# A change to a kernel

A Trainium2 kernel in Tile. Each change is traced through the code before it is run; then its result is given, and at the end why.

## The inputs

From the reference program:

~~~python
D_MODEL = 2048
BATCH = 1
SEQ = 512
DEPTH = 1
N_MIXERS = 4
D_FF = 4 * D_MODEL
NORM_EPS = 1e-6
FNET_GROUPS = 8
FNET_GC = D_MODEL // FNET_GROUPS
CONV_WIDTH = 31
GRID_W = 64
NA_HEADS = 16
NA_HEAD_DIM = D_MODEL // NA_HEADS
NA_WIN_H = 8
NA_WIN_W = 16
NA_QCOLS = 16
NA_KBAND = 2 * NA_WIN_W
S5_GC = 16
S5_GROUPS = D_MODEL // S5_GC
S5_STATE = 64
kernel_name = "hybrid_fnet_conformer_natten_s5_encoder"
~~~

The reference program's inputs, by name, type and shape:

~~~text
x: float32 [1, 512, 2048]
mix_norm: float32 [1, 2048]
fnet_w: float32 [1, 2048, 2048]
fnet_b: float32 [1, 2048]
conv_w_in: float32 [0, 2048, 4096]
conv_b_in: float32 [0, 4096]
conv_w_dw: float32 [0, 31, 2048]
conv_b_dw: float32 [0, 2048]
conv_ln_g: float32 [0, 2048]
conv_ln_b: float32 [0, 2048]
conv_w_out: float32 [0, 2048, 2048]
conv_b_out: float32 [0, 2048]
na_w_qkv: float32 [0, 2048, 6144]
na_q_gain: float32 [0, 128]
na_k_gain: float32 [0, 128]
na_rpb: float32 [0, 16, 15, 31]
na_w_o: float32 [0, 2048, 2048]
s5_w_in: float32 [0, 2048, 2048]
s5_a_re: float32 [0, 2, 128, 64]
s5_a_im: float32 [0, 2, 128, 64]
s5_log_dt: float32 [0, 2, 128]
s5_b_re: float32 [0, 2, 128, 64, 16]
s5_b_im: float32 [0, 2, 128, 64, 16]
s5_c_re: float32 [0, 2, 128, 16, 64]
s5_c_im: float32 [0, 2, 128, 16, 64]
s5_d: float32 [0, 128, 16]
s5_w_glu: float32 [0, 2048, 4096]
mlp_norm: float32 [1, 2048]
mlp_w1: float32 [1, 2048, 8192]
mlp_w2: float32 [1, 8192, 2048]
~~~

## The kernel

This version passes the check below.

~~~python
from contextlib import ExitStack
import numpy as np
import concourse.bass as bass
import concourse.tile as tile
from concourse import mybir
from concourse._compat import with_exitstack
F32 = mybir.dt.float32
F32R = mybir.dt.float32r
AF = mybir.ActivationFunctionType
ALU = mybir.AluOpType
P = 128
S = 512
D = 2048
DFF = 8192
G = 8
GC = D // G
EPS = 1e-6
NP = 258
NQ = 256
NT = P + 2 + P
NF = D // P
NE = 8
ZR = 40
AHEAD = 2
WARM = 10
WL0_AFTER = 11
FOLDS = (4, 5, 6, 7)
LOWS = (9, 9)
START = "zxc"
ADDED = (0, 1, 2)
SUM_AT = 5
HIGH0 = (6, 7)
SPLIT_WX = 11
EARLY = (0, 1)
BEGIN = 2
X_COLS = 3
X_SPLIT = 5
HIGH1 = 2
LOW1 = (3, 3)
PACE = 2
SQ_MID = 12
RAW_V = (0, 2, 4)
ORDERED = (mybir.EngineType.PE, mybir.EngineType.Activation, mybir.EngineType.DVE, mybir.EngineType.Pool)
ORTHO = 1.0 / float(np.sqrt(S * GC))
_A = np.arange(128)
_B = np.r_[128, 255:128:-1]
_GROUPS = np.arange(G)[:, None] * GC
_COLS = (_GROUPS[:, :, None] + np.stack([_A, _B])[None]).ravel()
_HALF = np.arange(128)
_FIRST = np.r_[_HALF, 128, 256 - _HALF[1:]]
_ORDER = np.r_[_FIRST, S - _FIRST[1:], 256]
_C1 = [("cc", P + 1), ("ss", P - 1)]
_C2 = [("tab", 4 * NT), ("zq", 1), ("sx", 1)]
_C3 = [("ex", G * P), ("ones", P)]
def _offsets(parts):
    off, at = {}, 0
    for name, n in parts:
        off[name] = at
        at += n
    return off, at
def _constants():
    c = np.arange(P)
    odd = (c % 2).astype(np.float64)
    cc = np.cos(2 * np.pi * ((c[:, None] * c[None, :]) % GC) / GC)
    cc[0] = 1 - odd
    cc[:, 0] = 1 - odd
    ss = np.sin(2 * np.pi * ((c[:, None] * c[None, :]) % GC) / GC)
    c1 = [cc, odd[:, None], ss[:, 1:]]
    kp = np.r_[_HALF, 128, 0]
    kq = np.r_[128, _HALF[1:]]
    tabs = []
    for t in range(4):
        n = _ORDER.reshape(2, P, 2)[t // 2, :, t % 2, None]
        tabs += [np.cos(2 * np.pi * ((n * kp) % S) / S) * ORTHO, np.sin(2 * np.pi * ((n * kq) % S) / S) * ORTHO]
    zq = np.ones((P, 1))
    zq[0] = 0.0
    sx = np.where((np.arange(P)[:, None] % 16) < G, 1.0, -1.0)
    c2 = [*tabs, zq, sx]
    ex = np.zeros((P, G, P))
    for g in range(G):
        ex[g, g] = odd
        ex[32 + g, g] = odd
    c3 = [ex.reshape(P, G * P), np.ones((P, P))]
    return [np.concatenate(v, 1).astype(np.float32) for v in ([np.eye(P)], c1, c2, c3)]
@with_exitstack
def fnet_mlp_kernel(ctx: ExitStack, tc, xt, xz, g2t, bt, wl, wx, w1, w2, c0, c1, c2, c3, out):
    nc = tc.nc
    small = ctx.enter_context(tc.tile_pool(name="small", bufs=1))
    wraw = ctx.enter_context(tc.tile_pool(name="wraw", bufs=3))
    wspl = ctx.enter_context(tc.tile_pool(name="wspl", bufs=2))
    tmp = ctx.enter_context(tc.tile_pool(name="tmp", bufs=2))
    ps = ctx.enter_context(tc.tile_pool(name="ps", bufs=8, space=bass.MemoryType.PSUM))
    keep = ctx.enter_context(tc.tile_pool(name="keep", bufs=1))
    def f32(t):
        return t.bitcast(F32)
    def bank():
        return ps.tile([P, 512], F32, name="ps")
    def load_w(src):
        raw = wraw.tile([P, D], F32, name="raw", tag="raw")
        nc.sync.dma_start(out=raw, in_=src)
        return raw
    def w_tiles():
        hi = wspl.tile([P, D], F32R, name="w_hi", tag="w_hi")
        lo = wspl.tile([P, D], F32R, name="w_lo", tag="w_lo")
        return hi, lo
    def split_w(raw, hi=None, lo=None):
        if hi is None:
            hi, lo = w_tiles()
        nc.scalar.copy(out=hi, in_=raw)
        nc.vector.tensor_tensor(out=lo, in0=raw, in1=f32(hi), op=ALU.subtract)
        return hi, lo
    def mm3(out_ps, l_hi, l_lo, r_hi, r_lo, start, stop):
        nc.tensor.matmul(out_ps, l_hi, r_hi, start=start, stop=False)
        nc.tensor.matmul(out_ps, l_hi, r_lo, start=False, stop=False)
        nc.tensor.matmul(out_ps, l_lo, r_hi, start=False, stop=stop)
    def rsqrt(v, r, y, t):
        nc.scalar.activation(out=t, in_=v, func=AF.Sqrt)
        nc.vector.reciprocal(out=y, in_=t)
        nc.vector.tensor_tensor(out=t, in0=y, in1=y, op=ALU.mult)
        nc.vector.tensor_tensor(out=t, in0=t, in1=v, op=ALU.mult)
        nc.vector.tensor_scalar(out=t, in0=t, scalar1=-0.5, scalar2=1.5, op0=ALU.mult, op1=ALU.add)
        nc.vector.tensor_tensor(out=r, in0=y, in1=t, op=ALU.mult)
        return r
    def in_program_order(first):
        info = mybir.DependencyInfo(mybir.DependencyClass.NoSync, mybir.DependencyReason.DATA)
        ahead = {}
        for ins in nc.cur_bb.bb.instructions[first:]:
            if ins.engine in ORDERED:
                if ins.engine in ahead:
                    tc.add_manual_dep(ins, ahead[ins.engine], info, reason="program order")
                ahead[ins.engine] = ins.name
    start = len(nc.cur_bb.bb.instructions)
    warm = small.tile([P, 1], F32, name="warm")
    nc.vector.memset(warm, 1.0)
    nc.scalar.activation(out=warm, in_=warm, func=AF.Sqrt)
    idle = small.tile([P, P], F32, name="idle")
    nc.vector.memset(idle, 0.0)
    idle_ps = bank()
    for _ in range(WARM):
        nc.tensor.matmul(idle_ps[:, :P], idle, idle, start=True, stop=True)
    c0_sb = small.tile([P, P + NF], F32, name="c0_sb")
    g2_sb = small.tile([P, NF], F32, name="g2_sb")
    b_sb = small.tile([P, NF], F32, name="b_sb")
    ones_r = small.tile([P, P], F32R, name="ones_r")
    pq = tc.alloc_tile_pool(name="pq", bufs=1, side="right")
    p_hi = [pq.tile([P, NP], F32R, name=f"p_hi{g}") for g in range(G)]
    p_lo = [pq.tile([P, NP], F32R, name=f"p_lo{g}") for g in range(G)]
    q_hi = [pq.tile([P, NQ], F32R, name=f"q_hi{g}") for g in range(G)]
    q_lo = [pq.tile([P, NQ], F32R, name=f"q_lo{g}") for g in range(G)]
    xs = pq.tile([P, NP], F32R, name="xs")
    wxs = pq.tile([P, D], F32R, name="wxs")
    ph = tc.alloc_tile_pool(name="ph", bufs=1, side="right")
    ph2 = tc.alloc_tile_pool(name="ph2", bufs=2, side="right")
    o1, n1 = _offsets(_C1)
    o2, n2 = _offsets(_C2)
    o3, n3 = _offsets(_C3)
    ident, g1_sb = c0_sb[:, :P], c0_sb[:, P:]
    c1_sb = ph.tile([P, n1], F32, name="c1_sb")
    c2_sb = ph.tile([P, n2], F32, name="c2_sb")
    ex_r = ph.tile([P, G * P], F32R, name="ex_r")
    x1 = [keep.tile([P, S], F32, name=f"x1_{f}") for f in range(NF)]
    xz_sb = ph.tile([P, 2 * S + 2], F32, name="xz_sb")
    z8 = ph.tile([P, S], F32R, name="z8")
    wx_raw = ph.tile([P, 256], F32, name="wx_raw")
    wx_hi = ph.tile([P, 256], F32R, name="wx_hi")
    wx_lo = ph.tile([P, 256], F32R, name="wx_lo")
    early_raw = []
    nc.sync.dma_start(out=c0_sb, in_=c0)
    nc.scalar.dma_start(out=x1[1], in_=xt[P:2 * P, :])
    for what in START:
        if what == "x":
            nc.sync.dma_start(out=x1[0], in_=xt[0:P, :])
        elif what == "z":
            nc.scalar.dma_start(out=xz_sb[0:ZR], in_=xz)
        elif what == "c":
            nc.sync.dma_start(out=c1_sb, in_=c1)
    for f in range(2, NF):
        nc.sync.dma_start(out=x1[f], in_=xt[f * P:(f + 1) * P, :])
        if f == WL0_AFTER:
            early_raw.append(load_w(wl[0]))
    nc.vector.memset(f32(ex_r), 0.0)
    nc.vector.memset(f32(z8), 0.0)
    nc.gpsimd.memset(f32(wxs), 0.0)
    nc.gpsimd.dma_start(out=ex_r[0:ZR], in_=c3[0:ZR, o3["ex"]:o3["ex"] + G * P])
    for t in [*p_hi, *p_lo, xs]:
        nc.gpsimd.memset(f32(t)[:, 257:NP], 0.0)
    nc.sync.dma_start(out=c2_sb, in_=c2)
    nc.sync.dma_start(out=wx_raw, in_=wx.rearrange("r (b c) -> (r b) c", b=8))
    early_raw.append(load_w(wl[1]))
    ccx = c1_sb[:, o1["cc"]:o1["cc"] + P + 1]
    ssx = c1_sb[:, o1["ss"]:o1["ss"] + P - 1]
    tab = c2_sb[:, o2["tab"]:o2["tab"] + 4 * NT]
    zq = c2_sb[:, o2["zq"]:o2["zq"] + 1]
    sx = c2_sb[:, o2["sx"]:o2["sx"] + 1]
    def chunk(v, t):
        return v.rearrange("p (h k q) -> p h q k", h=2, q=2)[:, t // 2, t % 2]
    H = D // 2
    raw = ph.tile([P, G, 4, 256], F32, name="raw")
    ms = ph.tile([P, 4, G], F32, name="ms")
    ones = ph.tile([P, 2], F32, name="ones")
    nc.vector.memset(ones, 1.0)
    nc.vector.memset(ms, 0.0)
    quads = [wspl.tile([P, D], F32, name=f"sq{i}", tag=("w_hi", "w_lo")[i]) for i in range(2)]
    added = [quads[i // 4][:, i % 4 * S:(i % 4 + 1) * S] for i in range(8)]
    def add_squares(g):
        if g in ADDED:
            i = 2 * ADDED.index(g)
            for k in (0, 1):
                if i + k:
                    nc.vector.tensor_tensor(out=added[0], in0=added[0], in1=added[i + k], op=ALU.add)
    def square_sums():
        vp = bank()[:, :8]
        for t in range(4):
            nc.tensor.matmul(vp[:, 2 * t:2 * t + 2], chunk(added[0], t), ones, start=True, stop=True)
        nc.vector.tensor_copy(out=ms[:, :, ADDED[0]], in_=vp.rearrange("p (t k) -> p t k", k=2)[:, :, 0])
    def transposes(g):
        if g in ADDED:
            return None
        tp = [bank(), bank()]
        for i in range(2):
            for t in range(4):
                o = (t % 2) * 256 + i * P
                nc.tensor.transpose(out=tp[t // 2][:, o:o + P], in_=chunk(x1[2 * g + i], t), identity=ident)
        return tp
    def squares(g, tp):
        if g in ADDED:
            i = 2 * ADDED.index(g)
            for k in (0, 1):
                nc.scalar.activation(out=added[i + k], in_=x1[2 * g + k], func=AF.Square)
            return
        for t in range(4):
            v = tp[t // 2][:, t % 2 * 256:t % 2 * 256 + 256]
            nc.scalar.activation(out=v, in_=v, func=AF.Square, accum_out=ms[:, t, g:g + 1])
    def fold_channels(g):
        xa, xb = x1[2 * g], x1[2 * g + 1]
        s = ph2.tile([P, S], F32, name="s", tag="s")
        ee = ph2.tile([P, S], F32, name="ee")
        oo = ph2.tile([P, S], F32, name="oo")
        ga = g1_sb[:, 2 * g:2 * g + 1]
        nc.scalar.mul(out=s, in_=xb, mul=g1_sb[:, 2 * g + 1:2 * g + 2])
        nc.vector.scalar_tensor_tensor(out=oo, in0=xa, scalar=ga, in1=s, op0=ALU.mult, op1=ALU.subtract)
        zeros = zero_rows() if g == 0 else iter([])
        next(zeros, None)
        nc.vector.scalar_tensor_tensor(out=ee, in0=xa, scalar=ga, in1=s, op0=ALU.mult, op1=ALU.add)
        next(zeros, None)
        return ee, oo
    def zero_rows():
        z0, z1 = xz_sb[0:ZR, 0:S], xz_sb[0:ZR, S:2 * S]
        nc.scalar.mul(out=z1, in_=z1, mul=xz_sb[0:ZR, 2 * S + 1:2 * S + 2])
        nc.vector.scalar_tensor_tensor(
            out=z0, in0=z0, scalar=xz_sb[0:ZR, 2 * S:2 * S + 1], in1=z1, op0=ALU.mult, op1=ALU.subtract
        )
        yield
        nc.scalar.copy(out=z8[0:ZR], in_=z0)
        nc.vector.tensor_tensor(out=z8[32:ZR], in0=z0[32:ZR], in1=f32(z8)[32:ZR], op=ALU.subtract)
        yield
    def channel_dft(g, ee, oo):
        banks = [bank(), bank()]
        for t in range(4):
            o = (t % 2) * 256 + P + 1
            nc.tensor.matmul(banks[t // 2][:, o:o + P - 1], chunk(oo, t), ssx, start=True, stop=True)
        yield
        for t in range(4):
            o = (t % 2) * 256
            pb = banks[t // 2]
            nc.tensor.matmul(pb[:, o:o + P + 1], chunk(ee, t), ccx, start=True, stop=False)
            nc.tensor.matmul(pb[:, o:o + P], chunk(z8, t), ex_r[:, g * P:(g + 1) * P], start=False, stop=True)
        yield banks
    def keep_raw(g, banks):
        for h in range(2):
            copy = nc.vector.tensor_copy if h == 0 and g in RAW_V else nc.scalar.copy
            copy(out=raw[:, g, 2 * h:2 * h + 2], in_=banks[h].rearrange("p (t k) -> p t k", t=2))
    def split_wx():
        nc.scalar.copy(out=wx_hi, in_=wx_raw)
        nc.vector.tensor_tensor(out=wx_lo, in0=wx_raw, in1=f32(wx_hi), op=ALU.subtract)
        for o, part in ((0, wx_hi), (32, wx_hi), (64, wx_lo)):
            nc.gpsimd.dma_start(out=wxs[o:o + 2 * G].rearrange("r (b c) -> r b c", b=8), in_=part)
    def scale_tables():
        mv = ph.tile([P, 4], F32, name="mv")
        nc.vector.reduce_sum(out=mv, in_=ms, axis=mybir.AxisListType.X)
        nc.vector.tensor_scalar(out=mv, in0=mv, scalar1=1.0 / D, scalar2=EPS, op0=ALU.mult, op1=ALU.add)
        r1 = rsqrt(mv, *(ph.tile([P, 4], F32, name=f"{v}1") for v in ("r", "y", "t")))
        for t in (1, 0, 2, 3):
            ts = tab[:, t * NT:(t + 1) * NT]
            if t % 3:
                nc.vector.tensor_scalar(out=ts, in0=ts, scalar1=r1[:, t:t + 1], scalar2=None, op0=ALU.mult)
            else:
                nc.scalar.mul(out=ts, in_=ts, mul=r1[:, t:t + 1])
    def parity_products(lhs, lo, width):
        bk = bank()
        outs = bk[:, 0:width], bk[:, width:2 * width]
        for odd in (1, 0):
            for t in (odd, 3 - odd):
                nc.tensor.matmul(outs[odd], lhs(t), tab[:, t * NT + lo:t * NT + lo + width], start=t < 2, stop=t >= 2)
        return outs
    def cos_columns(even, odd, tag="ee"):
        full = ph2.tile([P, NP], F32, name="full", tag=tag)
        nc.vector.tensor_tensor(out=full[:, 0:P], in0=even[:, 0:P], in1=odd[:, 0:P], op=ALU.add)
        nc.vector.tensor_tensor(out=full[:, P + 1:256], in0=even[:, 1:P], in1=odd[:, 1:P], op=ALU.subtract)
        nc.vector.tensor_tensor(
            out=full[:, P:257:P], in0=even[:, P:P + 2], in1=odd[:, P:P + 2], op=ALU.subtract
        )
        return full[:, :257]
    def sin_columns(even, odd):
        full = ph2.tile([P, NP], F32, name="full", tag="oo")
        nc.vector.tensor_tensor(out=full[:, 0:P], in0=odd, in1=even, op=ALU.add)
        nc.vector.tensor_tensor(out=full[:, P:256], in0=odd, in1=even, op=ALU.subtract)
        return full[:, :256]
    def odd_columns(odd_ps):
        odd = ph2.tile([P, P + 2], F32, name="odd", tag="odd", bufs=4)[:, :odd_ps.shape[1]]
        nc.scalar.copy(out=odd, in_=odd_ps)
        return odd
    def position_dft(g):
        cp = parity_products(lambda t: raw[:, g, t, 0:P], 0, P + 2)
        sp = parity_products(lambda t: raw[:, g, t, P:], P + 2, P)
        return cp, sp
    def position_columns(cp, sp):
        c_odd, s_odd = odd_columns(cp[1]), odd_columns(sp[1])
        return cos_columns(cp[0], c_odd), sin_columns(sp[0], s_odd)
    def position_split(g, fp, fq):
        nc.scalar.copy(out=p_hi[g][:, :257], in_=fp)
        nc.scalar.mul(out=q_hi[g], in_=fq, mul=zq)
        nc.vector.tensor_tensor(out=p_lo[g][:, :257], in0=fp, in1=f32(p_hi[g])[:, :257], op=ALU.subtract)
        nc.vector.scalar_tensor_tensor(out=q_lo[g], in0=fq, scalar=zq, in1=f32(q_hi[g]), op0=ALU.mult, op1=ALU.subtract)
    def fold_parts(raw_w):
        fw = tmp.tile([P, H], F32, name="fold", tag="tmp")
        nc.vector.tensor_tensor(out=fw, in0=raw_w[:, :H], in1=raw_w[:, H:], op=ALU.add)
        yield
        nc.vector.tensor_tensor(out=raw_w[:, :H], in0=raw_w[:, :H], in1=raw_w[:, H:], op=ALU.subtract)
        yield fw, raw_w[:, :H]
    def fold(f):
        if f < NF:
            return list(fold_parts(load_w(wl[f])))[1]
        raw_w = load_w(w1[f - NF + 2])
        return raw_w[:, :H], raw_w[:, H:]
    def split_high(hi, src, parts=(0, 1)):
        w = src[0].shape[1]
        for i in parts:
            nc.scalar.copy(out=hi[:, i * w:(i + 1) * w], in_=src[i])
    def split_low(src, hi, lo, i):
        w = src[0].shape[1]
        cs = slice(i * w, (i + 1) * w)
        nc.vector.tensor_tensor(out=lo[:, cs], in0=src[i], in1=f32(hi[:, cs]), op=ALU.subtract)
    channels = {}
    pending = {}
    folded = {}
    w_split = {}
    folds = [fold_parts(v) for v in early_raw]
    def fold_step(i):
        v = next(folds[i // 2])
        if i % 2:
            folded[i // 2] = v
    def fillers(g):
        if g == SPLIT_WX:
            split_wx()
        for i in range(4):
            if g == FOLDS[i]:
                fold_step(i)
        if g == HIGH0[0]:
            w_split[0] = w_tiles()
        for i in range(2):
            if g == HIGH0[i]:
                split_high(w_split[0][0], folded[0], (i,))
        for i in range(2):
            if g == LOWS[i]:
                split_low(folded[0], *w_split[0], i)
    channels[0] = fold_channels(0)
    tps = {0: transposes(0)}
    dft0 = channel_dft(0, *channels.pop(0))
    next(dft0)
    tps[1] = transposes(1)
    for g in range(G):
        if g and g + 1 < G:
            tps[g + 1] = transposes(g + 1)
        if g + 1 < G:
            channels[g + 1] = fold_channels(g + 1)
        squares(g, tps.pop(g))
        if g == G - 1:
            scale_tables()
        if g >= AHEAD:
            keep_raw(g - AHEAD, pending.pop(g - AHEAD))
        add_squares(g)
        if g == SUM_AT and ADDED:
            square_sums()
        *_, pending[g] = dft0 if g == 0 else channel_dft(g, *channels.pop(g))
        fillers(g)
    nc.gpsimd.dma_start(out=ones_r, in_=c3[:, o3["ones"]:o3["ones"] + P])
    fillers(8)
    for g in sorted(pending)[:-1]:
        keep_raw(g, pending.pop(g))
    fillers(9)
    banks_f = (bank(), bank())
    def linear_p(f, gs, mp):
        hi, lo = w_split[f]
        for g in gs:
            cs = slice(g * P, (g + 1) * P)
            mm3(mp[:, :NP], hi[:, cs], lo[:, cs], p_hi[g], p_lo[g], g == 0, False)
    def linear_x(f, mp):
        nc.tensor.matmul(mp[:, :NP], wxs[:, f * P:(f + 1) * P], xs, start=False, stop=True)
    def linear_q(f, gs, mq):
        hi, lo = w_split[f]
        for g in gs:
            cs = slice(H + g * P, H + (g + 1) * P)
            mm3(mq[:, :NQ], hi[:, cs], lo[:, cs], q_hi[g], q_lo[g], g == 0, g == G - 1)
    mp, mq = banks_f
    xcol = ph.tile([P, 4, 16, G], F32, name="xcol")
    src = raw[:, :, :, P].rearrange("p g t -> p t g").unsqueeze(2)
    pend = {g: position_dft(g) for g in range(2)}
    cols = {}
    for g in range(G + 1):
        if g < G:
            cols[g] = position_columns(*pend.pop(g))
        if g == 0:
            keep_raw(G - 1, pending.pop(G - 1))
            nc.vector.tensor_copy(out=xcol, in_=src.broadcast_to([P, 4, 16, G]))
        fillers(g + 10)
        if g == HIGH1:
            w_split[1] = w_tiles()
            split_high(w_split[1][0], folded[1], (0,))
        if g == HIGH1 + 1:
            split_high(w_split[1][0], folded[1], (1,))
        for i in range(2):
            if g == LOW1[i]:
                split_low(folded[1], *w_split[1], i)
        if g:
            position_split(g - 1, *cols.pop(g - 1))
        if g == X_COLS:
            full = cos_columns(even, odd_columns(odd), "s")
        if g == X_SPLIT:
            nc.scalar.mul(out=xs[:, :257], in_=full, mul=sx)
            nc.vector.scalar_tensor_tensor(
                out=xs[32:64, :257], in0=full[32:64], scalar=sx[32:64], in1=f32(xs)[32:64, :257], op0=ALU.mult, op1=ALU.subtract
            )
        if g + 2 < G:
            pend[g + 2] = position_dft(g + 2)
        if g == 0:
            even, odd = parity_products(lambda t: xcol[:, t].rearrange("p a b -> p (a b)"), 0, P + 2)
        if g:
            linear_p(0, [g - 1], mp)
            linear_q(0, [g - 1], mq)
        if g == G:
            linear_x(0, mp)
    nc.sync.dma_start(out=g2_sb, in_=g2t)
    nc.sync.dma_start(out=b_sb, in_=bt)
    ph2.release()
    ph.release()
    hp_pool = ctx.enter_context(tc.tile_pool(name="hs", bufs=1))
    h_hi = [hp_pool.tile([P, S], F32R, name=f"h_hi{f}") for f in range(NF)]
    sqacc = hp_pool.tile([P, S], F32, name="sqacc")
    early = tc.alloc_tile_pool(name="early", bufs=1)
    raw_early = [early.tile([P, D], F32, name=f"e_raw{j}") for j in range(2)]
    hi_early = [early.tile([P, D], F32R, name=f"e_hi{j}") for j in range(2)]
    hp_early = [bank() for _ in range(2)]
    todo = [(j, f) for f in range(NF) for j in range(2)]
    def products(hp, w, h, f, start=False, stop=False):
        nc.tensor.matmul(hp, w[:, f * P:(f + 1) * P], h[f], start=start and f == 0, stop=stop and f == NF - 1)
    def early_products(n, done):
        while todo and n and todo[0][1] < done:
            j, f = todo.pop(0)
            products(hp_early[j], hi_early[j], h_hi, f, start=True)
            n -= 1
    def add_output_square(f):
        sqf = sqacc if f == 0 else tmp.tile([P, 2, S], F32, name="sqf", tag="tmp")[:, 0]
        nc.scalar.activation(out=sqf, in_=x1[f], func=AF.Square)
        if f:
            nc.vector.tensor_tensor(out=sqacc, in0=sqacc, in1=sqf, op=ALU.add)
    def evacuate(f, mp, mq):
        bf = b_sb[:, f:f + 1]
        xx = x1[f]
        both = bass.AP(tensor=mp.tensor, offset=mp.offset, ap=[mp.ap[0], (1, 2), (1, 256)])
        xv = xx.rearrange("p (t k) -> p t k", t=2)
        yield nc.vector.scalar_tensor_tensor(out=xv, in0=both, scalar=bf, in1=xv, op0=ALU.add, op1=ALU.add)
        yield nc.vector.tensor_tensor(out=xx[:, 1:256], in0=xx[:, 1:256], in1=mq[:, 1:256], op=ALU.subtract)
        yield nc.vector.tensor_tensor(out=xx[:, 256:511], in0=xx[:, 256:511], in1=mq[:, 1:256], op=ALU.add)
        yield nc.scalar.mul(out=h_hi[f], in_=xx, mul=g2_sb[:, f:f + 1])
    for j in range(2):
        nc.sync.dma_start(out=raw_early[j], in_=w1[j])
    folded[2] = fold(2)
    for f in range(NF):
        if f:
            mp, mq = bank(), bank()
            gs = range(G)
            linear_p(f, gs, mp)
            linear_x(f, mp)
            linear_q(f, gs, mq)
            if f >= BEGIN:
                early_products(PACE, f)
        n = f + 2
        w_split[n] = w_tiles()
        split_high(w_split[n][0], folded[n])
        for j in range(2):
            if f == EARLY[j]:
                nc.scalar.copy(out=hi_early[j], in_=raw_early[j])
        ev = evacuate(f, mp, mq)
        for i in range(2):
            next(ev)
            if n < NF:
                split_low(folded[n], *w_split[n], i)
        for _ in ev:
            pass
        if n >= NF:
            for i in range(2):
                split_low(folded[n], *w_split[n], i)
        if f + 3 < NF + 2:
            folded[f + 3] = fold(f + 3)
    pq.release()
    hl_pool = ctx.enter_context(tc.tile_pool(name="hl", bufs=1, side="right"))
    h_lo = [hl_pool.tile([P, S], F32R, name=f"h_lo{f}") for f in range(NF)]
    for f in range(NF):
        nc.vector.scalar_tensor_tensor(
            out=h_lo[f], in0=x1[f], scalar=g2_sb[:, f:f + 1], in1=f32(h_hi[f]), op0=ALU.mult, op1=ALU.subtract
        )
    lo_early = [
        hl_pool.tile([P, D], F32R, name="e_lo0"),
        wspl.tile([P, D], F32R, name="e_lo1", tag="w_lo"),
    ]
    for j in range(2):
        nc.vector.tensor_tensor(out=lo_early[j], in0=raw_early[j], in1=f32(hi_early[j]), op=ALU.subtract)
    started = [(hp_early[j], hi_early[j], lo_early[j]) for j in range(2)]
    started += [(bank(), *w_split[NF + i]) for i in range(2)]
    first = {2: 0, 3: 0}
    for last in (NF - 2, NF - 1, NF):
        for i in (2, 3):
            if i == 3:
                early_products(len(todo), last)
            hp, hi, _ = started[i]
            for f in range(first[i], last):
                products(hp, hi, h_hi, f, start=True)
            first[i] = last
    for pair in (started[2:], started[:2]):
        for hp, _, lo in pair:
            for f in range(NF):
                products(hp, lo, h_hi, f)
        for hp, hi, _ in pair:
            for f in range(NF):
                products(hp, hi, h_lo, f, stop=True)
    for f in range(SQ_MID):
        add_output_square(f)
    next_w = split_w(load_w(w1[len(started)]))
    for f in range(SQ_MID, NF):
        add_output_square(f)
    waiting = [hp for hp, _, _ in started]
    in_program_order(start)
    early.release()
    ml = ctx.enter_context(tc.tile_pool(name="ml", bufs=1))
    def mlp_norm_scale():
        sq = tmp.tile([P, 2, S], F32R, name="sq", tag="tmp")
        sq_hi, sq_lo = sq[:, 0], sq[:, 1]
        nc.scalar.copy(out=sq_hi, in_=sqacc)
        nc.vector.tensor_tensor(out=sq_lo, in0=sqacc, in1=f32(sq_hi), op=ALU.subtract)
        rp = bank()
        nc.tensor.matmul(rp, ones_r, sq_hi, start=True, stop=False)
        nc.tensor.matmul(rp, ones_r, sq_lo, start=False, stop=True)
        v = sqacc
        nc.vector.tensor_scalar(out=v, in0=rp, scalar1=1.0 / D, scalar2=EPS, op0=ALU.mult, op1=ALU.add)
        yt = tmp.tile([P, 2, S], F32, name="yt", tag="tmp")
        return rsqrt(v, ml.tile([P, S], F32, name="r2"), yt[:, 0], yt[:, 1])
    def mlp1_matmuls(j):
        hi, lo = next_w if j == len(started) else split_w(load_w(w1[j]))
        hp = bank()
        for f in range(NF):
            cs = slice(f * P, (f + 1) * P)
            mm3(hp, hi[:, cs], lo[:, cs], h_hi[f], h_lo[f], f == 0, f == NF - 1)
        return hp
    a_hi = [None] * 8
    a_lo = [None] * 8
    def mlp1_activation(jj, hp, r2):
        ra = tmp.tile([P, 2, S], F32, name="ra", tag="tmp")
        rel, act = ra[:, 0], ra[:, 1]
        nc.vector.scalar_tensor_tensor(out=rel, in0=hp, scalar=0.0, in1=r2, op0=ALU.max, op1=ALU.mult)
        nc.vector.tensor_tensor(out=act, in0=rel, in1=rel, op=ALU.mult)
        a_hi[jj] = ml.tile([P, S], F32R, name=f"a_hi{jj}")
        a_lo[jj] = ml.tile([P, S], F32R, name=f"a_lo{jj}")
        nc.scalar.copy(out=a_hi[jj], in_=act)
        nc.vector.tensor_tensor(out=a_lo[jj], in0=act, in1=f32(a_hi[jj]), op=ALU.subtract)
    r2 = None
    for e in range(NE):
        for jj in range(8):
            if e or jj >= len(waiting):
                hp = mlp1_matmuls(e * 8 + jj)
                if r2 is None:
                    waiting.append(hp)
                    r2 = mlp_norm_scale()
                    for i, hp in enumerate(waiting):
                        mlp1_activation(i, hp, r2)
                else:
                    mlp1_activation(jj, hp, r2)
        for dp in range(8):
            hi, lo = split_w(load_w(w2[e * 8 + dp]))
            yp = [bank(), bank()]
            last = e == NE - 1 and dp == 7
            order = [(k, u) for u in range(2) for k in range(8)] if last else [(k, u) for k in range(8) for u in range(2)]
            for k, u in order:
                cs = slice(k * 256 + u * P, k * 256 + (u + 1) * P)
                mm3(yp[u], hi[:, cs], lo[:, cs], a_hi[k], a_lo[k], k == 0, k == 7)
            for u in range(2):
                d = dp * 2 + u
                nc.vector.tensor_tensor(out=x1[d], in0=x1[d], in1=yp[u], op=ALU.add)
                if e == NE - 1:
                    nc.sync.dma_start(out=out[d * P:(d + 1) * P, :], in_=x1[d])
def kernel(**inputs):
    import concourse.bacc as bacc
    from concourse.bass_utils import run_bass_kernel_spmd
    x = np.asarray(inputs["x"])[0]
    wf = np.asarray(inputs["fnet_w"])[0][:, _COLS]
    w1 = np.asarray(inputs["mlp_w1"])[0][_COLS]
    w2 = np.asarray(inputs["mlp_w2"])[0][:, _COLS]
    g1 = np.asarray(inputs["mix_norm"])[0]
    xt = x.T[:, _ORDER]
    wf4 = wf.reshape(G, GC, NF, P)
    c0, c1, c2, c3 = _constants()
    xz = np.zeros((ZR, 2 * S + 2), x.dtype)
    for o in (0, 32):
        xz[o:o + G] = np.concatenate([xt[0::GC], xt[128::GC], g1[0::GC, None], g1[128::GC, None]], 1)
    arrays = {
        "xt": xt[_COLS],
        "xz": xz,
        "g2t": np.asarray(inputs["mlp_norm"])[0][_COLS].reshape(NF, P).T,
        "bt": np.asarray(inputs["fnet_b"])[0][_COLS].reshape(NF, P).T,
        "wl": np.stack([wf4[:, _A], wf4[:, _B]]).transpose(3, 2, 0, 1, 4).reshape(NF, P, D),
        "wx": np.concatenate([wf[0::GC], wf[128::GC]]),
        "w1": w1.reshape(NF, P, DFF // P, P).transpose(2, 1, 0, 3).reshape(DFF // P, P, D),
        "w2": w2.reshape(NE, 8, P, 8, 256).transpose(0, 3, 2, 1, 4).reshape(NE * 8, P, D),
        "c0": np.concatenate([c0, g1[_COLS].reshape(NF, P).T], 1),
        "c1": c1,
        "c2": c2,
        "c3": c3,
    }
    arrays = {f"in_{k}": np.ascontiguousarray(v) for k, v in arrays.items()}
    nc = bacc.Bacc("TRN2", target_bir_lowering=False, num_devices=1)
    args = [
        nc.dram_tensor(k, v.shape, mybir.dt.from_np(v.dtype), kind="ExternalInput").ap()
        for k, v in arrays.items()
    ]
    args.append(nc.dram_tensor("out_0", (D, S), F32, kind="ExternalOutput").ap())
    with tile.TileContext(nc) as tc:
        fnet_mlp_kernel(tc, *args)
    res = run_bass_kernel_spmd(nc, [arrays], core_ids=[0]).results[0]["out_0"]
    full = np.empty((S, D), np.float32)
    full[np.ix_(_ORDER, _COLS)] = res.T
    return full[None]
~~~

## The check

Each version is built for the chip and then run in the instruction-level simulator with its race detector on. The run must end, and the outputs must be finite and agree with the reference within bounds. A version can fail by a data race, a semaphore race, a deadlock, NaN or inf, wrong values, a read of memory that it has not written, or a refusal by the build. The simulator fills memory that was never written with NaN and refuses most reads of bytes that still belong to an earlier tile. Tile gives a tile its slot at its first write; tiles of one tag take their slots in the order in which the code first writes them, while other ready work may be reordered; a deadlock over slots is found when the kernel is built.

## Change 1, to the kernel above

~~~diff
--- before.py
+++ after.py
@@ -31,16 +31,16 @@
 SUM_AT = 5
 HIGH0 = (6, 7)
 SPLIT_WX = 11
-EARLY = (0, 1)
-BEGIN = 2
 X_COLS = 3
 X_SPLIT = 5
 HIGH1 = 2
 LOW1 = (3, 3)
-PACE = 2
-SQ_MID = 12
 RAW_V = (0, 2, 4)
 ORDERED = (mybir.EngineType.PE, mybir.EngineType.Activation, mybir.EngineType.DVE, mybir.EngineType.Pool)
+NU = 64
+BLK = 7 * 256
+T1, T3, T2, T4, B11, B21, B22, B12 = range(8)
+PRODUCTS = (("P1", 0, 0, B11), ("P2", 0, 1, B21), ("P4", 0, 2, T4), ("P6", 1, 2, T2), ("P7", 1, 0, T3), ("P5", 1, 1, T1), ("P3", 1, 3, B22))
 ORTHO = 1.0 / float(np.sqrt(S * GC))
 _A = np.arange(128)
 _B = np.r_[128, 255:128:-1]
@@ -51,7 +51,7 @@
 _ORDER = np.r_[_FIRST, S - _FIRST[1:], 256]
 _C1 = [("cc", P + 1), ("ss", P - 1)]
 _C2 = [("tab", 4 * NT), ("zq", 1), ("sx", 1)]
-_C3 = [("ex", G * P), ("ones", P)]
+_C3 = [("ex", G * P)]
 def _offsets(parts):
     off, at = {}, 0
     for name, n in parts:
@@ -80,15 +80,16 @@
     for g in range(G):
         ex[g, g] = odd
         ex[32 + g, g] = odd
-    c3 = [ex.reshape(P, G * P), np.ones((P, P))]
+    c3 = [ex.reshape(P, G * P)]
     return [np.concatenate(v, 1).astype(np.float32) for v in ([np.eye(P)], c1, c2, c3)]
 @with_exitstack
-def fnet_mlp_kernel(ctx: ExitStack, tc, xt, xz, g2t, bt, wl, wx, w1, w2, c0, c1, c2, c3, out):
+def fnet_mlp_kernel(ctx: ExitStack, tc, xt, xz, g2t, bt, wl, wx, w1, w2, c0, c1, c2, c3, act_d, out):
     nc = tc.nc
     small = ctx.enter_context(tc.tile_pool(name="small", bufs=1))
-    wraw = ctx.enter_context(tc.tile_pool(name="wraw", bufs=3))
+    wraw = ctx.enter_context(tc.tile_pool(name="wraw", bufs=2))
     wspl = ctx.enter_context(tc.tile_pool(name="wspl", bufs=2))
-    tmp = ctx.enter_context(tc.tile_pool(name="tmp", bufs=2))
+    tmp = ctx.enter_context(tc.tile_pool(name="tmp", bufs=1))
+    mix = ctx.enter_context(tc.tile_pool(name="mix", bufs=2))
     ps = ctx.enter_context(tc.tile_pool(name="ps", bufs=8, space=bass.MemoryType.PSUM))
     keep = ctx.enter_context(tc.tile_pool(name="keep", bufs=1))
     def f32(t):
@@ -133,22 +134,31 @@
     warm = small.tile([P, 1], F32, name="warm")
     nc.vector.memset(warm, 1.0)
     nc.scalar.activation(out=warm, in_=warm, func=AF.Sqrt)
-    idle = small.tile([P, P], F32, name="idle")
-    nc.vector.memset(idle, 0.0)
+    all_ones = small.tile([P, P], F32, name="all_ones")
+    nc.vector.memset(all_ones, 1.0)
     idle_ps = bank()
     for _ in range(WARM):
-        nc.tensor.matmul(idle_ps[:, :P], idle, idle, start=True, stop=True)
+        nc.tensor.matmul(idle_ps[:, :P], all_ones, all_ones, start=True, stop=True)
+    sums = tmp.tile([P, D], F32, name="sums")
     c0_sb = small.tile([P, P + NF], F32, name="c0_sb")
     g2_sb = small.tile([P, NF], F32, name="g2_sb")
     b_sb = small.tile([P, NF], F32, name="b_sb")
-    ones_r = small.tile([P, P], F32R, name="ones_r")
-    pq = tc.alloc_tile_pool(name="pq", bufs=1, side="right")
-    p_hi = [pq.tile([P, NP], F32R, name=f"p_hi{g}") for g in range(G)]
-    p_lo = [pq.tile([P, NP], F32R, name=f"p_lo{g}") for g in range(G)]
-    q_hi = [pq.tile([P, NQ], F32R, name=f"q_hi{g}") for g in range(G)]
-    q_lo = [pq.tile([P, NQ], F32R, name=f"q_lo{g}") for g in range(G)]
-    xs = pq.tile([P, NP], F32R, name="xs")
-    wxs = pq.tile([P, D], F32R, name="wxs")
+    blk_a = ctx.enter_context(tc.tile_pool(name="blk_a", bufs=3, side="right"))
+    def columns(n):
+        t = blk_a.tile([P, 3602], F32R, name="cols", tag="blk_a")
+        at = 0
+        def take(w):
+            nonlocal at
+            at += w
+            return t[:, at - w:at]
+        return take
+    take = [columns(i) for i in range(3)]
+    p_hi = [take[0](NP) for g in range(G)]
+    p_lo = [take[1](NP) for g in range(G)]
+    qs = [take[g // 5](NQ) for g in range(15)] + [take[2](NQ)]
+    q_hi, q_lo = qs[:G], qs[G:]
+    xs = take[0](NP)
+    wxs = take[2](D)
     ph = tc.alloc_tile_pool(name="ph", bufs=1, side="right")
     ph2 = tc.alloc_tile_pool(name="ph2", bufs=2, side="right")
     o1, n1 = _offsets(_C1)
@@ -158,7 +168,8 @@
     c1_sb = ph.tile([P, n1], F32, name="c1_sb")
     c2_sb = ph.tile([P, n2], F32, name="c2_sb")
     ex_r = ph.tile([P, G * P], F32R, name="ex_r")
-    x1 = [keep.tile([P, S], F32, name=f"x1_{f}") for f in range(NF)]
+    x3 = [keep.tile([P, 3, S], F32, name="x3", tag="x3", bufs=5) for _ in range(5)]
+    x1 = [x3[f // 3][:, f % 3] for f in range(NF - 1)] + [keep.tile([P, S], F32, name="x15")]
     xz_sb = ph.tile([P, 2 * S + 2], F32, name="xz_sb")
     z8 = ph.tile([P, S], F32R, name="z8")
     wx_raw = ph.tile([P, 256], F32, name="wx_raw")
@@ -322,17 +333,16 @@
         nc.scalar.mul(out=q_hi[g], in_=fq, mul=zq)
         nc.vector.tensor_tensor(out=p_lo[g][:, :257], in0=fp, in1=f32(p_hi[g])[:, :257], op=ALU.subtract)
         nc.vector.scalar_tensor_tensor(out=q_lo[g], in0=fq, scalar=zq, in1=f32(q_hi[g]), op0=ALU.mult, op1=ALU.subtract)
-    def fold_parts(raw_w):
-        fw = tmp.tile([P, H], F32, name="fold", tag="tmp")
+    def fold_parts(raw_w, n):
+        fw = sums[:, n % 2 * H:(n % 2 + 1) * H]
         nc.vector.tensor_tensor(out=fw, in0=raw_w[:, :H], in1=raw_w[:, H:], op=ALU.add)
         yield
         nc.vector.tensor_tensor(out=raw_w[:, :H], in0=raw_w[:, :H], in1=raw_w[:, H:], op=ALU.subtract)
         yield fw, raw_w[:, :H]
     def fold(f):
         if f < NF:
-            return list(fold_parts(load_w(wl[f])))[1]
-        raw_w = load_w(w1[f - NF + 2])
-        return raw_w[:, :H], raw_w[:, H:]
+            return list(fold_parts(load_w(wl[f]), f))[1]
+        return None
     def split_high(hi, src, parts=(0, 1)):
         w = src[0].shape[1]
         for i in parts:
@@ -345,7 +355,7 @@
     pending = {}
     folded = {}
     w_split = {}
-    folds = [fold_parts(v) for v in early_raw]
+    folds = [fold_parts(v, n) for n, v in enumerate(early_raw)]
     def fold_step(i):
         v = next(folds[i // 2])
         if i % 2:
@@ -384,7 +394,6 @@
             square_sums()
         *_, pending[g] = dft0 if g == 0 else channel_dft(g, *channels.pop(g))
         fillers(g)
-    nc.gpsimd.dma_start(out=ones_r, in_=c3[:, o3["ones"]:o3["ones"] + P])
     fillers(8)
     for g in sorted(pending)[:-1]:
         keep_raw(g, pending.pop(g))
@@ -444,26 +453,42 @@
     nc.sync.dma_start(out=b_sb, in_=bt)
     ph2.release()
     ph.release()
-    hp_pool = ctx.enter_context(tc.tile_pool(name="hs", bufs=1))
-    h_hi = [hp_pool.tile([P, S], F32R, name=f"h_hi{f}") for f in range(NF)]
-    sqacc = hp_pool.tile([P, S], F32, name="sqacc")
-    early = tc.alloc_tile_pool(name="early", bufs=1)
-    raw_early = [early.tile([P, D], F32, name=f"e_raw{j}") for j in range(2)]
-    hi_early = [early.tile([P, D], F32R, name=f"e_hi{j}") for j in range(2)]
-    hp_early = [bank() for _ in range(2)]
-    todo = [(j, f) for f in range(NF) for j in range(2)]
-    def products(hp, w, h, f, start=False, stop=False):
-        nc.tensor.matmul(hp, w[:, f * P:(f + 1) * P], h[f], start=start and f == 0, stop=stop and f == NF - 1)
-    def early_products(n, done):
-        while todo and n and todo[0][1] < done:
-            j, f = todo.pop(0)
-            products(hp_early[j], hi_early[j], h_hi, f, start=True)
-            n -= 1
-    def add_output_square(f):
-        sqf = sqacc if f == 0 else tmp.tile([P, 2, S], F32, name="sqf", tag="tmp")[:, 0]
-        nc.scalar.activation(out=sqf, in_=x1[f], func=AF.Square)
-        if f:
-            nc.vector.tensor_tensor(out=sqacc, in0=sqacc, in1=sqf, op=ALU.add)
+    blk_b = ctx.enter_context(tc.tile_pool(name="blk_b", bufs=5, side="right"))
+    def block(i):
+        return (blk_a if i % 8 < 3 else blk_b).tile(
+            [P, 2 * BLK], F32R, name="blk", tag="blk_a" if i % 8 < 3 else "blk_b"
+        )
+    total = bank()
+    half = [None] * 9
+    pairs = [None] * 8
+    def half_scaled(f):
+        if f % 2 == 0:
+            half[f // 2] = mix.tile([P, 8, 256], F32, name="halves", tag="mix")
+        to = half[f // 2][:, B11:B12 + 1:B12 - B11] if f % 2 == 0 else half[f // 2][:, B21:B22 + 1]
+        nc.scalar.mul(out=to, in_=x1[f].rearrange("p (t k) -> p t k", t=2), mul=g2_sb[:, f:f + 1])
+    def square(f):
+        sq = half[f // 2][:, 2 * (f % 2):2 * (f % 2) + 2]
+        nc.scalar.activation(out=sq, in_=x1[f].rearrange("p (t k) -> p t k", t=2), func=AF.Square)
+    def add_square(f):
+        sq = half[f // 2][:, 2 * (f % 2):2 * (f % 2) + 2]
+        nc.tensor.matmul(total, all_ones, sq, start=f == 0, stop=f == NF - 1)
+    def sub(out, a, b):
+        return nc.vector.tensor_tensor(out=out, in0=a, in1=b, op=ALU.subtract)
+    def add(out, a, b):
+        return nc.vector.tensor_tensor(out=out, in0=a, in1=b, op=ALU.add)
+    def combine(t, made):
+        w = t.shape[2]
+        sub(made[:, T1:T3 + 1], t[:, B12].unsqueeze(1).broadcast_to([P, 2, w]), t[:, B11:B22 + 1:2])
+        sub(made[:, T2], t[:, B11], made[:, T3])
+        sub(made[:, T4], t[:, B21], made[:, T2])
+    def make_pair(i):
+        t = half[i]
+        combine(t, t)
+        pairs[i] = block(i + 3)
+        hi, lo = (pairs[i][:, k * BLK:(k + 1) * BLK] for k in range(2))
+        src = t[:, :B12].rearrange("p s k -> p (s k)")
+        nc.scalar.copy(out=hi, in_=src)
+        sub(lo, src, f32(hi))
     def evacuate(f, mp, mq):
         bf = b_sb[:, f:f + 1]
         xx = x1[f]
@@ -472,9 +497,65 @@
         yield nc.vector.scalar_tensor_tensor(out=xv, in0=both, scalar=bf, in1=xv, op0=ALU.add, op1=ALU.add)
         yield nc.vector.tensor_tensor(out=xx[:, 1:256], in0=xx[:, 1:256], in1=mq[:, 1:256], op=ALU.subtract)
         yield nc.vector.tensor_tensor(out=xx[:, 256:511], in0=xx[:, 256:511], in1=mq[:, 1:256], op=ALU.add)
-        yield nc.scalar.mul(out=h_hi[f], in_=xx, mul=g2_sb[:, f:f + 1])
-    for j in range(2):
-        nc.sync.dma_start(out=raw_early[j], in_=w1[j])
+    raws = {}
+    quads_of = {}
+    def load_unit(n):
+        if n < NU:
+            raws[n] = load_w(w1[n])
+    def prepare(n):
+        if n >= NU:
+            return
+        r = raws.pop(n).rearrange("p (s k) -> p s k", s=4)
+        c = sums.rearrange("p (s k) -> p s k", s=4)
+        hi = [keep.tile([P, 3, S], F32R, name="a_hi", tag="x3", bufs=5), wspl.tile([P, 4, S], F32R, name="b_hi", tag="w_hi")]
+        lo = [keep.tile([P, 3, S], F32R, name="a_lo", tag="x3", bufs=5), wspl.tile([P, 4, S], F32R, name="b_lo", tag="w_lo")]
+        nc.scalar.copy(out=hi[0], in_=r[:, :3])
+        sub(c[:, 0], r[:, 3], r[:, 0])
+        add(c[:, 2], c[:, 0], r[:, 2])
+        add(c[:, 1], r[:, 3], r[:, 2])
+        sub(c[:, 3], r[:, 1], c[:, 2])
+        yield
+        nc.scalar.copy(out=hi[1], in_=c)
+        sub(lo[0], r[:, :3], f32(hi[0]))
+        sub(lo[1], c, f32(hi[1]))
+        quads_of[n] = hi, lo
+        yield
+    def multiply(n, banks):
+        hi, lo = quads_of.pop(n)
+        u = n % 4
+        for name, part, slot, mov in PRODUCTS:
+            if u == 0:
+                banks[name] = bank()
+            for v in range(2):
+                out_ps = banks[name][:, v * 256:(v + 1) * 256]
+                for k in range(2):
+                    cs = slice((2 * k + v) * P, (2 * k + v + 1) * P)
+                    w_hi, w_lo = hi[part][:, slot, cs], lo[part][:, slot, cs]
+                    b = pairs[2 * u + k]
+                    m_hi, m_lo = b[:, mov * 256:(mov + 1) * 256], b[:, BLK + mov * 256:BLK + (mov + 1) * 256]
+                    first, end = u == 0 and k == 0, u == 3 and k == 1
+                    for i, (w, m) in enumerate(((w_hi, m_hi), (w_hi, m_lo), (w_lo, m_hi))):
+                        nc.tensor.matmul(
+                            out_ps, w, m, start=first and v == 0 and i == 0, stop=end and v == 1 and i == 2, skip_group_check=True
+                        )
+    def first_copy(banks, act):
+        nc.scalar.copy(out=act[:, 0], in_=banks["P1"])
+    def gather(banks, act):
+        c11, c21, c22, c12 = (act[:, i] for i in range(4))
+        add(c12, banks["P6"], c11)
+        add(c11, banks["P2"], c11)
+        add(c22, banks["P7"], c12)
+        add(c21, banks["P4"], c22)
+        add(c12, banks["P5"], c12)
+        add(c22, banks["P5"], c22)
+        add(c12, banks["P3"], c12)
+    def activate(p, act, r2):
+        for h in range(2):
+            v = act[:, 2 * h:2 * h + 2].rearrange("p s (t k) -> p (s t) k", t=2)
+            rr = r2[:, h * 256:(h + 1) * 256].unsqueeze(1).broadcast_to([P, 4, 256])
+            nc.vector.scalar_tensor_tensor(out=v, in0=v, scalar=0.0, in1=rr, op0=ALU.max, op1=ALU.mult)
+        nc.scalar.activation(out=act, in_=act, func=AF.Square)
+        nc.scalar.dma_start(out=act_d[p].rearrange("p (s k) -> p s k", s=4), in_=act)
     folded[2] = fold(2)
     for f in range(NF):
         if f:
@@ -483,14 +564,11 @@
             linear_p(f, gs, mp)
             linear_x(f, mp)
             linear_q(f, gs, mq)
-            if f >= BEGIN:
-                early_products(PACE, f)
+            add_square(f - 1)
         n = f + 2
-        w_split[n] = w_tiles()
-        split_high(w_split[n][0], folded[n])
-        for j in range(2):
-            if f == EARLY[j]:
-                nc.scalar.copy(out=hi_early[j], in_=raw_early[j])
+        if n < NF:
+            w_split[n] = w_tiles()
+            split_high(w_split[n][0], folded[n])
         ev = evacuate(f, mp, mq)
         for i in range(2):
             next(ev)
@@ -498,106 +576,109 @@
                 split_low(folded[n], *w_split[n], i)
         for _ in ev:
             pass
-        if n >= NF:
-            for i in range(2):
-                split_low(folded[n], *w_split[n], i)
-        if f + 3 < NF + 2:
+        half_scaled(f)
+        square(f)
+        nc.sync.dma_start(out=out[f * P:(f + 1) * P, :], in_=x1[f])
+        if f + 3 < NF:
             folded[f + 3] = fold(f + 3)
-    pq.release()
-    hl_pool = ctx.enter_context(tc.tile_pool(name="hl", bufs=1, side="right"))
-    h_lo = [hl_pool.tile([P, S], F32R, name=f"h_lo{f}") for f in range(NF)]
-    for f in range(NF):
-        nc.vector.scalar_tensor_tensor(
-            out=h_lo[f], in0=x1[f], scalar=g2_sb[:, f:f + 1], in1=f32(h_hi[f]), op0=ALU.mult, op1=ALU.subtract
-        )
-    lo_early = [
-        hl_pool.tile([P, D], F32R, name="e_lo0"),
-        wspl.tile([P, D], F32R, name="e_lo1", tag="w_lo"),
-    ]
-    for j in range(2):
-        nc.vector.tensor_tensor(out=lo_early[j], in0=raw_early[j], in1=f32(hi_early[j]), op=ALU.subtract)
-    started = [(hp_early[j], hi_early[j], lo_early[j]) for j in range(2)]
-    started += [(bank(), *w_split[NF + i]) for i in range(2)]
-    first = {2: 0, 3: 0}
-    for last in (NF - 2, NF - 1, NF):
-        for i in (2, 3):
-            if i == 3:
-                early_products(len(todo), last)
-            hp, hi, _ = started[i]
-            for f in range(first[i], last):
-                products(hp, hi, h_hi, f, start=True)
-            first[i] = last
-    for pair in (started[2:], started[:2]):
-        for hp, _, lo in pair:
-            for f in range(NF):
-                products(hp, lo, h_hi, f)
-        for hp, hi, _ in pair:
-            for f in range(NF):
-                products(hp, hi, h_lo, f, stop=True)
-    for f in range(SQ_MID):
-        add_output_square(f)
-    next_w = split_w(load_w(w1[len(started)]))
-    for f in range(SQ_MID, NF):
-        add_output_square(f)
-    waiting = [hp for hp, _, _ in started]
+        if f % 2 == 0 and 2 <= f < 12:
+            make_pair(f // 2 - 1)
+        if f == NF - 3:
+            load_unit(0)
+            load_unit(1)
+    add_square(NF - 1)
+    unit = prepare(0)
+    next(unit)
+    next(unit)
+    for i in (5, 6, 7):
+        make_pair(i)
+    load_unit(2)
     in_program_order(start)
-    early.release()
-    ml = ctx.enter_context(tc.tile_pool(name="ml", bufs=1))
-    def mlp_norm_scale():
-        sq = tmp.tile([P, 2, S], F32R, name="sq", tag="tmp")
-        sq_hi, sq_lo = sq[:, 0], sq[:, 1]
-        nc.scalar.copy(out=sq_hi, in_=sqacc)
-        nc.vector.tensor_tensor(out=sq_lo, in0=sqacc, in1=f32(sq_hi), op=ALU.subtract)
-        rp = bank()
-        nc.tensor.matmul(rp, ones_r, sq_hi, start=True, stop=False)
-        nc.tensor.matmul(rp, ones_r, sq_lo, start=False, stop=True)
-        v = sqacc
-        nc.vector.tensor_scalar(out=v, in0=rp, scalar1=1.0 / D, scalar2=EPS, op0=ALU.mult, op1=ALU.add)
-        yt = tmp.tile([P, 2, S], F32, name="yt", tag="tmp")
-        return rsqrt(v, ml.tile([P, S], F32, name="r2"), yt[:, 0], yt[:, 1])
-    def mlp1_matmuls(j):
-        hi, lo = next_w if j == len(started) else split_w(load_w(w1[j]))
-        hp = bank()
-        for f in range(NF):
-            cs = slice(f * P, (f + 1) * P)
-            mm3(hp, hi[:, cs], lo[:, cs], h_hi[f], h_lo[f], f == 0, f == NF - 1)
-        return hp
-    a_hi = [None] * 8
-    a_lo = [None] * 8
-    def mlp1_activation(jj, hp, r2):
-        ra = tmp.tile([P, 2, S], F32, name="ra", tag="tmp")
-        rel, act = ra[:, 0], ra[:, 1]
-        nc.vector.scalar_tensor_tensor(out=rel, in0=hp, scalar=0.0, in1=r2, op0=ALU.max, op1=ALU.mult)
-        nc.vector.tensor_tensor(out=act, in0=rel, in1=rel, op=ALU.mult)
-        a_hi[jj] = ml.tile([P, S], F32R, name=f"a_hi{jj}")
-        a_lo[jj] = ml.tile([P, S], F32R, name=f"a_lo{jj}")
-        nc.scalar.copy(out=a_hi[jj], in_=act)
-        nc.vector.tensor_tensor(out=a_lo[jj], in0=act, in1=f32(a_hi[jj]), op=ALU.subtract)
-    r2 = None
-    for e in range(NE):
-        for jj in range(8):
-            if e or jj >= len(waiting):
-                hp = mlp1_matmuls(e * 8 + jj)
-                if r2 is None:
-                    waiting.append(hp)
-                    r2 = mlp_norm_scale()
-                    for i, hp in enumerate(waiting):
-                        mlp1_activation(i, hp, r2)
-                else:
-                    mlp1_activation(jj, hp, r2)
-        for dp in range(8):
-            hi, lo = split_w(load_w(w2[e * 8 + dp]))
-            yp = [bank(), bank()]
-            last = e == NE - 1 and dp == 7
-            order = [(k, u) for u in range(2) for k in range(8)] if last else [(k, u) for k in range(8) for u in range(2)]
-            for k, u in order:
-                cs = slice(k * 256 + u * P, k * 256 + (u + 1) * P)
-                mm3(yp[u], hi[:, cs], lo[:, cs], a_hi[k], a_lo[k], k == 0, k == 7)
-            for u in range(2):
-                d = dp * 2 + u
-                nc.vector.tensor_tensor(out=x1[d], in0=x1[d], in1=yp[u], op=ALU.add)
-                if e == NE - 1:
-                    nc.sync.dma_start(out=out[d * P:(d + 1) * P, :], in_=x1[d])
+    yt = mix.tile([P, 4, S], F32, name="yt", tag="mix")
+    r2 = yt[:, 0]
+    nc.vector.tensor_scalar(out=yt[:, 3], in0=total, scalar1=1.0 / D, scalar2=EPS, op0=ALU.mult, op1=ALU.add)
+    r2 = rsqrt(yt[:, 3], small.tile([P, S], F32, name="r2"), yt[:, 1], yt[:, 2])
+    banks, act = {}, None
+    done = None
+    for n in range(NU):
+        p, u = divmod(n, 4)
+        if n:
+            load_unit(n + 2)
+        unit = prepare(n + 1)
+        next(unit, None)
+        if u == 0:
+            act = mix.tile([P, 4, S], F32, name="act", tag="mix")
+        multiply(n, banks)
+        if u == 3:
+            first_copy(banks, act)
+        next(unit, None)
+        if u == 0 and done:
+            activate(*done, r2)
+            done = None
+        if u == 3:
+            gather(banks, act)
+            done = p, act
+    activate(*done, r2)
+    loaded = {}
+    ready = {}
+    def load_act(p):
+        if p < 16:
+            loaded[p] = mix.tile([P, 4, S], F32, name="a_raw", tag="mix")
+            nc.scalar.dma_start(out=loaded[p], in_=act_d[p].rearrange("p (s k) -> p s k", s=4))
+    def split_act(p):
+        if p >= 16:
+            return
+        src = loaded.pop(p)
+        hi, lo = (block(2 * p + k)[:, :4 * S].rearrange("p (s k) -> p s k", s=4) for k in range(2))
+        nc.scalar.copy(out=hi, in_=src)
+        sub(lo, src, f32(hi))
+        ready[p] = hi, lo
+    def positions(t, k):
+        v = k % 2 * 256
+        return t[:, 0:4:3, v:v + 256] if k < 2 else t[:, 1:3, v:v + 256]
+    split2 = {}
+    NG = 64
+    def load2(m):
+        if m < NG:
+            raws[m] = load_w(w2[m])
+    def prepare2(m):
+        if m < NG:
+            split2[m] = split_w(raws.pop(m))
+    load_act(0)
+    load2(0)
+    load_act(1)
+    load2(1)
+    split_act(0)
+    prepare2(0)
+    split_act(1)
+    for m in range(NG):
+        e, dp = divmod(m, 8)
+        load2(m + 2)
+        if dp in (0, 2):
+            load_act(2 * e + 2 + dp // 2)
+        prepare2(m + 1)
+        if dp in (4, 6):
+            split_act(2 * e + 2 + dp // 2 - 2)
+        hi, lo = split2.pop(m)
+        yp = [bank(), bank()]
+        last = m == NG - 1
+        order = [(k, u) for u in range(2) for k in range(8)] if last else [(k, u) for k in range(8) for u in range(2)]
+        for k, u in order:
+            cs = slice(k * 256 + u * P, k * 256 + (u + 1) * P)
+            a_hi, a_lo = (positions(t, k % 4) for t in ready[2 * e + k // 4])
+            mm3(yp[u], hi[:, cs], lo[:, cs], a_hi, a_lo, k == 0, k == 7)
+        ys = keep.tile([P, 3, S], F32, name="ys", tag="x3", bufs=5)
+        for u in range(2):
+            nc.scalar.copy(out=ys[:, u], in_=yp[u])
+            if last:
+                nc.gpsimd.dma_start(out=out[(2 * dp + u) * P:(2 * dp + u + 1) * P, :], in_=ys[:, u], accum_op=ALU.add)
+        if not last:
+            to = out[2 * dp * P:(2 * dp + 2) * P, :].rearrange("(u p) s -> p u s", p=P)
+            nc.gpsimd.dma_start(out=to, in_=ys[:, :2], accum_op=ALU.add)
+def _quads(w):
+    q = w.reshape(4, 2, 2, P, 16, 2, 2, P).transpose(4, 0, 3, 5, 2, 1, 6, 7)
+    q = np.stack([q[:, :, :, 0, 0], q[:, :, :, 0, 1], q[:, :, :, 1, 1], q[:, :, :, 1, 0]], 3)
+    return q.reshape(NU, P, D)
 def kernel(**inputs):
     import concourse.bacc as bacc
     from concourse.bass_utils import run_bass_kernel_spmd
@@ -619,7 +700,7 @@
         "bt": np.asarray(inputs["fnet_b"])[0][_COLS].reshape(NF, P).T,
         "wl": np.stack([wf4[:, _A], wf4[:, _B]]).transpose(3, 2, 0, 1, 4).reshape(NF, P, D),
         "wx": np.concatenate([wf[0::GC], wf[128::GC]]),
-        "w1": w1.reshape(NF, P, DFF // P, P).transpose(2, 1, 0, 3).reshape(DFF // P, P, D),
+        "w1": _quads(w1),
         "w2": w2.reshape(NE, 8, P, 8, 256).transpose(0, 3, 2, 1, 4).reshape(NE * 8, P, D),
         "c0": np.concatenate([c0, g1[_COLS].reshape(NF, P).T], 1),
         "c1": c1,
@@ -627,11 +708,12 @@
         "c3": c3,
     }
     arrays = {f"in_{k}": np.ascontiguousarray(v) for k, v in arrays.items()}
-    nc = bacc.Bacc("TRN2", target_bir_lowering=False, num_devices=1)
+    nc = bacc.Bacc("TRN2", target_bir_lowering=False, num_devices=1, dynamic_dma_scratch_size=4096)
     args = [
         nc.dram_tensor(k, v.shape, mybir.dt.from_np(v.dtype), kind="ExternalInput").ap()
         for k, v in arrays.items()
     ]
+    args.append(nc.dram_tensor("act_d", (16, P, D), F32).ap())
     args.append(nc.dram_tensor("out_0", (D, S), F32, kind="ExternalOutput").ap())
     with tile.TileContext(nc) as tc:
         fnet_mlp_kernel(tc, *args)
~~~

### Trace

1. The diff, hunk by hunk.
- Constants: `EARLY`, `BEGIN`, `PACE`, `SQ_MID` go; `NU`, `BLK = 1792`, Strassen slots `T1..B12` and `PRODUCTS` come. `ones` leaves `_C3`.
- Pools: `wraw` 3 to 2, `tmp` 2 to 1, new `mix` with `bufs=2`.
- `all_ones` replaces `idle`; `sums` is one fixed tile.
- `p_*`, `q_*`, `xs`, `wxs` become column ranges of three `blk_a` tiles. `x1` becomes views of five `x3` tiles plus `x15`.
- `fold_parts` writes halves of `sums`.
- `blk_b` (5 slots) opens after `ph` is released; `half_scaled`, `square`, `add_square`, `make_pair` are new.
- `prepare`, `multiply`, `gather`, `activate` form MLP1; activations go to DRAM `act_d`.
- The linear loop now makes halves, squares and five pairs; three more pairs come after it.
- MLP2 reloads `act_d` and accumulates into `out` by DMA.
- Host: `_quads`, smaller DMA scratch, `act_d`.

2. Column ranges of `blk_a`. `take[0]` hands out 8·258 + 5·256 + 258 = 3602, exactly the width. `take[1]` hands out 2064 + 1280 = 3344. `take[2]` hands out 6·256 + 2048 = 3584. For `qs`, `g // 5` over 0..14 gives 0, 1, 2. No range overlaps or overruns.

3. Space, in bytes per partition. `small`: 32 + 512 + 576 + 64 + 64 + 2048 = 3296. `wraw` 16384, `wspl` 32768, `tmp` 8192, `mix` 2·8192 = 16384, `keep` 5·6144 + 2048 = 32768. Sum 109792. `blk_a` is 3·14432 (14408 padded to 32) = 43296, giving 153088.
With `ph` (about 53664) and `ph2` (about 14464) the first phase holds about 221216. With `blk_b` 5·14336 = 71680 the second holds 224768. The SBUF page of the Trainium skill gives 224 KiB active less the descriptor scratch; `dynamic_dma_scratch_size=4096` would leave about 225280 if that argument sets the carveout. Both phases then fit, the second by only a few hundred bytes.

4. `x3` slots. Five tiles hold features 0..14. `prepare(0)` takes two slots after the loop, by which time the out DMA, `half_scaled` and `square` of features 0..5 have been issued, and none of them waits on `prepare(0)`. The last readers of `x1[0]` are therefore ahead. That tag advances on its own account.

5. Operands of the new halves. `half_scaled` for even f writes `half[:, 4:8:3]`, slots 4 and 7; for odd f it writes slots 5 and 6. `square` writes slots 0,1 or 2,3, all four read by `add_square`, then overwritten by `combine`. In `combine`, `t[:, B11:B22 + 1:2]` is slots 4 and 6, two planes against a broadcast of two. `T2` reads `T3` just made and `T4` reads `T2`. Every byte is written before it is read.

6. Blocks for pairs. `pairs[i] = block(i + 3)`: i = 0..4 give indices 3..7, so `blk_b`, five slots. i = 5, 6, 7 give 8, 9, 10, and 8 % 8 = 0, so `blk_a`. Those slots hold `p_*`, `q_*`, `xs` and `wxs`, read by the `linear_*` calls up to f = 15. So pairs 5..7 cannot be built inside the loop, and the code puts them after it: `for i in (5, 6, 7): make_pair(i)`.

7. That raises a question about `mix`: can two slots carry the halves that stay unconsumed? The allocation is `half[f // 2] = mix.tile([P, 8, 256], F32, name="halves", tag="mix")` at each even f, first written by the ACT multiply in `half_scaled`. Each tile is 8192 bytes and lives until `make_pair(i)`, which reads it in `combine`, `scalar.copy` and `sub`. The only call in the loop is `if f % 2 == 0 and 2 <= f < 12: make_pair(f // 2 - 1)`.
- f = 0: `half[0]` takes slot 0.
- f = 2: `half[1]` takes slot 1, then `make_pair(0)` frees slot 0.
- f = 4: `half[2]` takes slot 0, then `make_pair(1)` frees slot 1.
- f = 6: `half[3]` slot 1, pair 2 frees slot 0. f = 8: `half[4]` slot 0, pair 3 frees slot 1.
- f = 10: `half[5]` slot 1, pair 4 frees slot 0.
- f = 12: `half[6]` slot 0; 12 < 12 is false, nothing is freed.
- f = 14: `half[7]` needs a slot, while `half[5]` and `half[6]` hold both.

8. Could pair 5 be scheduled ahead of f = 14's first write? Its `combine` runs on DVE and its `nc.scalar.copy(out=hi, in_=src)` on ACT. Both are traced after the loop. `in_program_order(start)` is called after `make_pair(5..7)` and chains every ACT, DVE, PE and Pool instruction of this region to the one before it on its engine. So the ACT copy of pair 5 stands behind `half_scaled(14)` on ACT. `half_scaled(14)` needs the release of `half[5]`, and that release needs the ACT copy of pair 5. The cycle closes.

9. Does another path free a slot? `half_scaled` is the only writer that opens `half[7]`, and no other `mix` tile precedes `yt`. Besides, pair 5's `hi` needs a `blk_a` slot, freed only after the f = 15 linear products. Nothing between f = 12 and f = 14 drops a reference; the cycle holds on every order.

10. Remaining places, briefly. `banks` needs seven PSUM tiles, and `total` occupies the eighth until the `tensor_scalar` into `yt[:, 3]`, which precedes them. `r2` is in `small`, written by `rsqrt` before `activate`. The accumulating DMA comes from GpSimd, where the DMA page of the Trainium skill puts accumulation. The `matmul` with a three-dimensional moving operand into a flat bank has the same 512 elements; the printed lines show no refusal. Nothing here is met with more certainty than step 8.

11. Forecast. The tracing seems to complete, the space to fit, and the scheduler then to stop at `half_scaled(14)`: three live `halves` tiles over two `mix` slots, with the release of the oldest ordered behind the waiter. It is certain on every schedule and is found when the kernel is built, so a slot deadlock is expected first; a builder refusal while tracing is the lesser possibility.

Verdict before the run: it deadlocks (chance of passing: 5 in 100).

### Result

The version deadlocked.

~~~text
DeadlockException: Deadlock detected!
Tile halves_1749 (needed by I-1750, InstActivation from kernel.py::468) is waiting for a slot of tag 'mix' of pool 'mix' (bufs=2); all of that tag's slots are held by halves_1475, halves_1618.
Tile raw_1842 (needed by I-1843, InstDMACopy from kernel.py::101) is waiting for a slot of tag 'raw' (without tag= or offset=, a tile's tag is its name) of pool 'wraw' (bufs=2); all of that tag's slots are held by raw_1690, raw_1692.
If the tiles on a line above must be live at the same time, raise bufs= for their tag or give some of them another tag.
  line 718, in kernel: with tile.TileContext(nc) as tc:
~~~

## Trying a fix

Steps 7 and 8 found it: `halves_1749` is `half[7]`, and `halves_1475` and `halves_1618` are `half[5]` and `half[6]` in the two `mix` slots. `raw_1842`, the tile of `load_unit(2)`, only waits behind that stop, for `prepare(0)`. `half[7]` needs storage outside `mix`.

~~~diff
--- before.py
+++ after.py
@@ -464,5 +464,8 @@
     def half_scaled(f):
         if f % 2 == 0:
-            half[f // 2] = mix.tile([P, 8, 256], F32, name="halves", tag="mix")
+            if f < NF - 2:
+                half[f // 2] = mix.tile([P, 8, 256], F32, name="halves", tag="mix")
+            else:
+                half[f // 2] = sums.rearrange("p (s k) -> p s k", s=8)
         to = half[f // 2][:, B11:B12 + 1:B12 - B11] if f % 2 == 0 else half[f // 2][:, B21:B22 + 1]
         nc.scalar.mul(out=to, in_=x1[f].rearrange("p (t k) -> p t k", t=2), mul=g2_sb[:, f:f + 1])
@@ -588,9 +591,9 @@
             load_unit(1)
     add_square(NF - 1)
+    for i in (5, 6, 7):
+        make_pair(i)
     unit = prepare(0)
     next(unit)
     next(unit)
-    for i in (5, 6, 7):
-        make_pair(i)
     load_unit(2)
     in_program_order(start)
~~~

The last reads of folded weights in `sums` come at f = 13, so its 2048 columns can hold `half[7]` from f = 14 without new space. Building pairs 5 to 7 before `prepare(0)` keeps that data until it is consumed, and the raw slots then advance. A third `mix` buffer would exceed the room in step 3. The chief risk is a hidden fault in the MLP stages, such as DRAM ordering or the smaller DMA scratch; a pass is still likelier. Chance of passing: 80 in 100.

The patched version passed the check.

The run confirms that the slot deadlock is gone and that no further fault stops the check; the patched version was not run on a chip. The patch cures the fault. It gives up `prepare(0)` ahead of pairs 5 to 7: its writes to `sums` now wait for `make_pair(7)`. Moving only `make_pair(7)` ahead of `prepare(0)` would likely serve too, since pairs 5 and 6 do not read `sums`. No run tested either hunk alone.

## Why change 1 failed

A tile of a rotating tag gets its slot at its first write, and only after all uses of the slot's earlier tile. The limit comes from `bufs=2` on `mix`; the edges that fix the order come from `in_program_order(start)`. Before the change there was no `mix` tag: each `h_hi` tile had a name, and so a slot, of its own, and `add_output_square` consumed each square as soon as it was made.

On a chip. The build stops while the instructions are being ordered, so no program exists and nothing reaches a chip.

The trace in hindsight. Steps 7 and 8 decided it, and they hold. Step 9 rightly excludes another path, and step 6 rightly says that their blocks wait for the last `linear_*` reads. Its "cannot be built inside the loop" is too strong: those reads are issued early in the trip f = 15, so pairs 5 and 6 could be built later in that trip. That would still be behind `half_scaled(14)`, so the forecast does not change. The trace did not foresee the message's second line, on `raw`.

Step 3 made its fit depend on what `dynamic_dma_scratch_size=4096` leaves. The patched version keeps the same pools and `r2` in `small`, and it was built and passed, so the fit is borne out, though the run prints no byte total. Step 10's three-dimensional moving operand also stands in the patched version, which ran in the simulator.

To carry over. When tiles of a rotating tag are consumed in a loop whose releases stop early, count the live tiles on each remaining trip. Then check whether program-order edges, or any other dependencies, put the missing release behind the write that needs the slot.
